# A change to a kernel

A Trainium2 kernel in raw Bass. Each change is traced through the code before it is run; then its result is given, and at the end why.

## The inputs

From the reference program:

~~~python
D_MODEL = 1024
BATCH = 1
SEQ = 256
DEPTH = 2
CHUNK = 64
Q_BLOCK = 128
ROPE_THETA = 500000.0
HEAD_DIM = 64
MLA_HEADS = 8
DIFF_HEADS = 4
FOX_HEADS = 4
D_MIX = (MLA_HEADS + DIFF_HEADS + FOX_HEADS) * HEAD_DIM
MLA_Q_RANK = 384
MLA_KV_RANK = 256
MLA_NOPE = 64
MLA_ROPE = 32
MLA_V = HEAD_DIM
DIFF_QK = HEAD_DIM // 2
DIFF_V = HEAD_DIM
DIFF_ROT = DIFF_QK // 4
DIFF_W = DIFF_HEADS * HEAD_DIM
FOX_W = FOX_HEADS * HEAD_DIM
IN_SPLITS = (MLA_Q_RANK, MLA_KV_RANK, MLA_ROPE,
             DIFF_W, DIFF_W, DIFF_W,
             FOX_W, FOX_W, FOX_W, FOX_HEADS)
IN_COLS = MLA_Q_RANK + MLA_KV_RANK + MLA_ROPE + 3 * DIFF_W + 3 * FOX_W + FOX_HEADS
N_EXPERTS = 16
N_GROUPS = 4
GROUP_SIZE = N_EXPERTS // N_GROUPS
TOP_K = 2
D_EXPERT = 512
DEEPNORM_ALPHA = (2 * DEPTH) ** 0.25
DEEPNORM_BETA = (8 * DEPTH) ** -0.25
LN_EPS = 1e-5
RMS_EPS = 1e-6
NEG_INF = -1e30
F32 = jnp.float32
D_FF = 2816
FFN_RESIDUAL = 0.5
SSD_HEADS = 16
SSD_HEAD_DIM = 64
SSD_GROUPS = 2
WINDOW = 128
def setup_inputs(seed=0):
    out = dict(first_inputs(seed))
    for name, value in second_inputs(seed + 1).items():
        if name != "x":
            out[name + "_2"] = value
    return out
def setup_inputs(seed=0):
    import zlib
    import numpy as np
    out = dict(_drawn_inputs(seed))
    spreads = {}
    factors = {'mla_q_norm_g': 8.0,
     'mla_kv_norm_g': 3.213,
     'diff_lam_k1': 3.323,
     'diff_subln_g': 2.715,
     'mem_norm_2': 7.332,
     'mem_knorm_2': 8.0,
     'ssd_conv_b_2': 3.858,
     'attn_bqkv_2': 4.569,
     'attn_qnorm_2': 7.84,
     'attn_knorm_2': 8.0,
     'attn_sinks_2': 18.825,
     'attn_bo_2': 4.142,
     'xattn_norm_2': 8.0,
     'xattn_qnorm_2': 8.0}
    for name, (base, spread) in spreads.items():
        noise = np.random.default_rng([zlib.crc32(name.encode()), seed]).standard_normal(out[name].shape)
        drawn = base * np.exp(spread * noise) if base else spread * noise
        out[name] = jnp.asarray(drawn.astype(out[name].dtype))
    for name, factor in factors.items():
        out[name] = (out[name] * factor).astype(out[name].dtype)
    return out
~~~

## The kernel

This version passes the check below. Parts that the changes do not touch are left out, as marked.

~~~python
from collections import Counter, namedtuple
from dataclasses import dataclass
from contextlib import ExitStack
import math
import numpy as np
import concourse.bass as bass
from concourse import mybir
F32 = mybir.dt.float32
F32R = mybir.dt.float32r
I32 = mybir.dt.int32
ACT = mybir.ActivationFunctionType
ALU = mybir.AluOpType
AXX = mybir.AxisListType.X
D, T, DEPTH, HD = 1024, 256, 2, 64
F, NE, FE = 2816, 16, 512
CW = 2048
# ... lines 17 to 21 left out
IN_PARTS = {"cq": 384, "ckv": 256, "kr": 32, "dq": 256, "dk": 256, "dv": 256, "fq": 256, "fk": 256, "fv": 256, "ff": 4}
IN_ORDER = ("dq", "dk", "dv", "fq", "fk", "fv", "ff", "kr", "cq", "ckv")
IN_COLS = sum(IN_PARTS.values())
# ... lines 25 to 66 left out
        at, i = 64 * (h % 2) + 32 * (h // 2 % 2), h // 4
# ... lines 68 to 78 left out
    at, out = 0, {}
# ... lines 80 to 101 left out
    at = 0
# ... lines 103 to 109 left out
def plan_moving(K, N, wide=512):
    out = []
    for n0 in range(0, N, wide):
        w = min(wide, N - n0)
        per = CW // w
# ... lines 115 to 118 left out
def pack_moving(W, wide=512):
    K, N = W.shape
# ... lines 121 to 163 left out
def pack_weights(i):
    out = {}
    for l in range(DEPTH):
        at, cols = 0, {}
# ... lines 168 to 173 stand in the diff
        out[f"uq{l}"] = pack_moving(i["mla_w_uq"][l])
        out[f"ukv{l}"] = pack_moving(i["mla_w_ukv"][l])
# ... lines 176 to 250 left out
    def tick(self, *keys, sem=None, by=1):
        sem = sem or self.name
        self.n[sem] += by
        for key in keys:
            self.K.at[key] = Mark(sem, self.n[sem])
        return self.K.sem[sem], by
# ... lines 257 to 259 left out
    def need(self, *keys):
        out = []
        for key in keys:
            if key is None or self.dry:
                continue
            if isinstance(key, list):
                out += self.need(*key)
                continue
            sem, value = key if isinstance(key, Mark) else self.K.at[key]
            if value > self.seen.get(sem, 0):
                self.seen[sem] = value
                out.append((self.K.sem[sem], value))
        return out
# ... lines 273 to 285 left out
        after = Counter(c.n)
# ... lines 287 to 329 left out
def mixed(main, side, places):
    at = 0
    for place in places:
        while at < place:
            next(main)
            at += 1
        next(side)
    run(side)
    run(main)
# ... lines 339 to 351 left out
def bc(ap, axis, n):
    ap = ap.unsqueeze(axis)
    shape = list(ap.shape)
    shape[axis] = n
    return ap.broadcast_to(shape)
# ... lines 357 to 360 left out
PAIRS = [(0, 1), (2, 3)]
# ... lines 362 to 369 left out
class Kernel:
# ... lines 371 to 386 left out
        self.maskr = sb("maskr", 640, F32R)
        self.identr = self.maskr[:, 0:128]
# ... lines 389 to 393 left out
        self.bank = [ctx.enter_context(nc.psum_tensor(f"bank{i}", [128, 512], F32)) for i in range(8)]
# ... lines 395 to 397 left out
        self.at = {}
        self.ident = self.c("ident")
        self.zto = self.c("zto")
        self.tri, self.ones = self.zto[:, 128:256], self.zto[:, 256:384]
        self.lam = self.small[:, 0:8]
# ... lines 403 to 427 left out
    def room(self, at, n, count=None):
        if count is None:
            return self.scr[:, at:at + n]
        return [self.scr[:, at + i * n:at + (i + 1) * n] for i in range(count)]
# ... lines 432 to 434 left out
        name, at, n = self.chunks[i]
# ... lines 436 to 472 left out
    def moving_pe(self, t, c, S, name, Kd, N, ready, free, src=None, turned=False, pairs=PAIRS, wide=512, quarters=None):
# ... lines 474 to 522 left out
    def pair_pe(self, t, c, S, name, f, bank, ready, free, turned=False):
# ... lines 524 to 560 left out
    def turn_pe(self, t, c, S, tag, src, kts, ready, free, b0=4, strip=None):
# ... lines 562 to 572 left out
    def turn_act(self, a, c, S, tag, kts, scale=None, free=None, hi=None, b0=4):
        hi = self.thi if hi is None else hi
        for n, k0 in enumerate(range(0, kts, 2)):
# ... lines 576 to 582 left out
            else:
                for j in range(kk):
                    a.activation(hi[:, (k0 + j) * T:(k0 + j + 1) * T], bank[:, j * T:(j + 1) * T], ACT.Copy,
                                 scale=self.vec(scale, k0 + j)).then_inc(*c.tick((S, tag, "hi", n)))
    def turn_dve(self, v, c, S, tag, kts, scale=None, free=None, hi=None, lo=None, b0=4):
# ... lines 588 to 605 left out
    def turned(S, tag, kts=8):
# ... lines 607 to 622 left out
        for tt in range(2):
# ... lines 624 to 628 left out
        for tt in range(2):
# ... lines 630 to 642 left out
        for tt in range(2):
# ... lines 644 to 667 left out
        for tt in range(2):
            self.rms_act(a, c, S, ("n", tt), src[tt], 1, D, ready[tt], 64 + 8 * tt, junk)
    def rms_x_dve(self, v, c, S, src, out):
        for tt in range(2):
# ... lines 672 to 677 left out
        for tt in range(2):
# ... lines 679 to 686 left out
    def heads_pe(self, t, c, S, tag, src, n, width, ready, banks, free):
        for m, part in enumerate(self.blocks(n)):
            bank = self.bank[banks[m % len(banks)]]
            for w in c.need(ready, (S, tag, "ev", m - len(banks)) if m >= len(banks) else free[m]):
                t.wait_ge(*w)
            for j, (i, tt) in enumerate(part):
                ins = t.transpose(bank[0:width, j * 128:(j + 1) * 128], src(tt, i), self.ident)
            ins.then_inc(*c.tick((S, tag, "tp", m)))
    def heads_act(self, a, c, S, tag, n, width, dst, banks, p0=0, free=None):
        for m, part in enumerate(self.blocks(n)):
            if m % 2 == 0:
                for w in c.need((S, tag, "tp", m), free):
                    a.wait_ge(*w)
                i0 = part[0][0] * T
                a.activation(dst[p0:p0 + width, i0:i0 + len(part) * 128],
                             self.bank[banks[m % len(banks)]][0:width, :len(part) * 128], ACT.Copy).then_inc(
                    *c.tick((S, tag, "ev", m)))
    def heads_dve(self, v, c, S, tag, n, width, dst, banks, p0=0, free=None):
        for m, part in enumerate(self.blocks(n)):
            if m % 2:
                for w in c.need((S, tag, "tp", m), free):
                    v.wait_ge(*w)
                i0 = part[0][0] * T
                v.tensor_copy(dst[p0:p0 + width, i0:i0 + len(part) * 128],
                              self.bank[banks[m % len(banks)]][0:width, :len(part) * 128]).then_inc(
# ... lines 712 to 717 stand in the diff
            for p in range(4):
                order.append((u, p))
                yield
            order.append((u, 4))
        order = []
        interleave([one(u) for u in range(n)], 2)
        return order
    def attention_pe(self, t, c, S, units, ready, free, sc, pt, lean=False, order=None):
        for u, p in order or self.parts(len(units)):
            unit = units[u]
            H, nk = len(unit["heads"]), unit["nk"]
            per, nt, dv = 512 // nk, nk // 128, unit["dv"]
            if p == 0:
                for w in c.need(unit.get("ready", ready), (S, "o" if lean else "exp", u - 2) if u > 1 else free[u]):
                    t.wait_ge(*w)
                if "banked" in unit:
                    m = unit["banked"](t, [self.bank[b] for b in PAIRS[u % 2]], unit["heads"])
                for j in range(H if "scores" in unit else 0):
                    bank = self.bank[PAIRS[u % 2][j // per]]
                    if "mask" in unit and j % per == 0:
                        hb = min(per, H - j)
                        t.matmul(bank[:, :hb * nk], self.identr, bc(unit["mask"], 1, hb), start=True, stop=False)
                    m = unit["scores"](t, bank[:, (j % per) * nk:(j % per + 1) * nk], unit["heads"][j],
                                       j % per == per - 1 or j == H - 1)
                m.then_inc(*c.tick((S, "scores", u)))
            elif p == 3:
                for n in range(H * nt // 4):
                    prior = [(S, "pt", w, n) for w in range(u) if units[w]["nb"] > n][-1:]
                    for w in c.need((S, "exp", u), prior or free[2]):
                        t.wait_ge(*w)
                    for q in range(4):
                        at = (4 * n + q) * 128
                        m = t.transpose(self.bank[4 + n][:, q * 128:(q + 1) * 128], sc[u % 2][:, at:at + 128], self.ident)
                    m.then_inc(*c.tick((S, "pT", u, n)))
            elif p == 4:
                hp = 512 // dv
                for i in range((H + hp - 1) // hp):
                    hb = min(hp, H - i * hp)
                    if lean:
                        bank, prior = self.bank[PAIRS[u % 2][i]], None
                    else:
                        bank = self.bank[6 + (u + i) % 2]
                        prior = [(S, "o", u - 1), (S, "o", u - 2) if u > 1 else None] if u else free[3]
                    for w in c.need([(S, "pt", u, n) for n in range(H * nt // 4)], prior):
                        t.wait_ge(*w)
                    for j in range(i * hp, i * hp + hb):
                        for k in range(nt):
                            m = t.matmul(bank[:, (j - i * hp) * dv:(j - i * hp + 1) * dv],
                                         pt[u % 2][:, (j * nt + k) * 128:(j * nt + k + 1) * 128],
                                         unit["v"](j, k), start=(k == 0), stop=(k == nt - 1))
                    m.then_inc(*c.tick((S, "pv", u, i)))
            yield
    def attention_dve(self, v, c, S, units, pt, st2=None, lean=False, order=None):
        for u, p in order or self.parts(len(units)):
            unit = units[u]
            H, nk = len(unit["heads"]), unit["nk"]
            per, nt, dv, scale = 512 // nk, nk // 128, unit["dv"], unit["scale"]
            c0 = 96 + 80 * (u % 2)
            m, s, x, b = (self.st[:, c0 + 16 * i:c0 + 16 * i + H] for i in range(4))
            if p == 1:
                for i in range((H + per - 1) // per):
                    hb = min(per, H - i * per)
                    for w in c.need((S, "scores", u), (S, "o", u - 2) if u > 1 else None):
# ... lines 781 to 785 left out
                if "shift" in unit:
                    v.scalar_tensor_tensor(m, m, scale, unit["shift"], ALU.mult, ALU.add).then_inc(*c.tick())
                    for w in c.need(c.last):
                        v.wait_ge(*w)
                    v.tensor_tensor(b, unit["shift"], m, ALU.subtract).then_inc(*c.tick((S, "bias", u)))
                elif "sink" in unit:
                    v.scalar_tensor_tensor(r3(m, H // 2), r3(m, H // 2), scale, unit["sink"], ALU.mult, ALU.max).then_inc(
# ... lines 793 to 795 left out
                    v.tensor_tensor(r3(x, H // 2), unit["sink"], r3(m, H // 2), ALU.subtract).then_inc(*c.tick())
                    v.tensor_scalar(b, m, -1.0, None, ALU.mult).then_inc(*c.tick((S, "bias", u)))
                else:
                    v.tensor_scalar(b, m, -scale, None, ALU.mult).then_inc(*c.tick((S, "bias", u)))
            elif p == 3:
# ... lines 801 to 807 left out
                if "lam" in unit:
                    for w in c.need(c.last):
                        v.wait_ge(*w)
                    v.tensor_scalar(s[:, 1:H:2], s[:, 1:H:2], unit["lam"], None, ALU.mult).then_inc(*c.tick())
# ... lines 812 to 816 left out
            elif p == 4:
                hp = 512 // dv
                for i in range((H + hp - 1) // hp):
# ... lines 820 to 824 left out
                    if "lam" in unit:
# ... lines 826 to 829 left out
                        v.tensor_tensor(r3(unit["out"], dv), o8[:, 0:hb:2, :], o8[:, 1:hb:2, :], ALU.subtract).then_inc(
# ... lines 831 to 834 left out
                    else:
                        v.tensor_tensor(r3(unit["out"], dv)[:, i * hp:i * hp + hb, :], ps, rr, ALU.mult).then_inc(
                            *c.tick((S, "o", u)))
            yield
    def attention_act(self, a, c, S, units, sc, pt, order=None):
        for u, p in order or self.parts(len(units)):
            unit = units[u]
            H, nk, scale = len(unit["heads"]), unit["nk"], unit["scale"]
            per, nt = 512 // nk, nk // 128
            c0 = 96 + 80 * (u % 2)
            s, x, b = (self.st[:, c0 + 16 * i:c0 + 16 * i + H] for i in (1, 2, 3))
            if p == 2:
                for j in range(H):
                    for w in c.need((S, "bias", u), [(S, "pT", u - 2, n) for n in range(units[u - 2]["nb"])] if u > 1 else None):
# ... lines 849 to 854 left out
            elif p == 3:
                for w in c.need((S, "pT", u, 0), (S, "o", u - 2) if u > 1 else None):
                    a.wait_ge(*w)
                a.activation(pt[u % 2][:, 0:512], self.bank[4][:, :], ACT.Copy).then_inc(*c.tick((S, "pt", u, 0)))
            yield
    def gated_pe(self, t, c, S, name, plan, ready, turned, free4, free0, aside=None, quad=False):
# ... lines 861 to 897 left out
    def gated_act(self, a, c, S, name, plan, at, gate=False, aside=None, quad=False, factor=None):
# ... lines 899 to 916 left out
    def gated_pool(self, g, c, S, plan, at, gate, aside=None):
# ... lines 918 to 925 left out
    def gated_dve(self, v, c, S, name, plan, at, gate=False, aside=None, quad=False, factor=None):
# ... lines 927 to 939 left out
                        v.tensor_copy(factor.row, self.bank[0][:, :T]).then_inc(*c.tick((S, "row")))
# ... lines 941 to 955 left out
    def add_dve(self, v, c, S, name, pair_turn, bias=None, split=True):
# ... lines 957 to 961 left out
        for tt in range(2):
# ... lines 963 to 975 left out
    def xs(S):
        return [(S, "x", 0), (S, "x", 1)]
    def half_squares_act(self, a, c, S, before, junk):
        for tt in range(2):
# ... lines 980 to 997 left out
        for tt in range(2):
# ... lines 999 to 1007 left out
        for tt in range(2):
# ... lines 1009 to 1029 left out
        for tt in range(2):
# ... lines 1031 to 1036 left out
        xs = self.mixer_rooms()["y"]
        for tt in range(2):
# ... lines 1039 to 1051 left out
    def mixer_rooms(self):
        q_at = 2 * IN_COLS
        at = q_at + 4096
        proj = self.room(0, IN_COLS, 2)
# ... lines 1056 to 1062 stand in the diff
        R["o_mla"] = self.room(q_at, 512, 2)
        R["o_diff"] = [self.gb_[:, 1152 + 256 * tt:1408 + 256 * tt] for tt in range(2)]
        R["o_fox"] = [self.col(proj, tt, "fq") for tt in range(2)]
        return R
    @staticmethod
    def col(proj, tt, n):
        return proj[tt][:, IN_AT[n]:IN_AT[n] + IN_PARTS[n]]
    def mixer_units(self, l, S):
        R = self.mixer_rooms()
# ... lines 1072 to 1106 stand in the diff
    PLAN = [(0, 0), None, (0, 1), (1, 0), None, (0, 2), (1, 1), None, (0, 3), (1, 2), None, (0, 4), (1, 3), None, (1, 4), None,
            (2, 0), None, (2, 1), (3, 0), None, (2, 2), (3, 1), None,
            (2, 3), None, (3, 2), (2, 4), None, (3, 3), (4, 0), None, (4, 1), None, None, (3, 4), (4, 2), (4, 3), None,
# ... lines 1110 to 1113 left out
        for tt in range(2):
            self.rms_act(a, c, S, ("dn", tt), o[tt], 4, 64, (S, "o", 2), 80 + 8 * tt, self.gb_[:, 1088:1152])
    def diff_means_dve(self, v, c, S):
        for tt in range(2):
            self.rms_dve(v, c, S, ("dn", tt), 4, 64, 1e-6, 80 + 8 * tt)
    def diff_pow(self, g, c, S):
        for tt in range(2):
            self.rms_pool(g, c, S, ("dn", tt), 4, 80 + 8 * tt)
    def diff_scaled_dve(self, v, c, l, S, o):
        lam_init = 0.8 - 0.6 * math.exp(-0.3 * l)
        for tt in range(2):
# ... lines 1125 to 1127 left out
            v.tensor_tensor(x, x, bc(self.st[:, col + 4:col + 8], 2, 64), ALU.mult).then_inc(*c.tick())
# ... lines 1129 to 1132 left out
    def mixer_pe(self, t, c, l):
        S, (before, ln, src) = f"mix{l}", self.before_mixer(l)
        R = self.mixer_rooms()
        proj, q, kf = R["proj"], R["q"], R["kf"]
        col = lambda tt, i: self.col(proj, tt, i)
        wi_a, wi_b, wi_c, uq, ukv, wo_b, wo_a = (f"{n}{l}" for n in ("wi_a", "wi_b", "wi_c", "uq", "ukv", "wo_b", "wo_a"))
        ev = lambda name, turn: [(S, name, "ev", turn, tt) for tt in range(2)]
        for w in c.need("const" if l == 0 else joined(before)):
            t.wait_ge(*w)
        self.ln_turn_pe(t, c, S, "x", before, src, [None] * 4)
# ... lines 1143 to 1162 stand in the diff
            t.matmul(self.bank[6][:, 0:4], self.tri, lf[0], start=True, stop=True)
            t.matmul(self.bank[6][:, 4:8], self.ones, lf[0], start=True, stop=False)
            t.matmul(self.bank[6][:, 4:8], self.tri, lf[1], start=False, stop=True).then_inc(*c.tick((S, "cums")))
# ... lines 1166 to 1182 left out
            self.turn_pe(t, c, S, "ob", None, 4, [(S, "dn", 0), (S, "dn", 1), (S, "o", 4)], self.heads(S, "hk", 8)[2:], b0=6,
                         strip=lambda tt, k: R["o_diff" if k < 2 else "o_fox"][tt][:, k % 2 * 128:k % 2 * 128 + 128])
# ... lines 1185 to 1191 stand in the diff
        wo = self.moving_pe(t, c, S, wo_a, 512, D, self.turned(S, "oa", 4), [[(S, "o", 6)] * 2, [(S, "o", 7)] * 2], turned=True,
                            quarters=512)
# ... lines 1194 to 1197 left out
        for tt in range(2):
# ... lines 1199 to 1205 left out
        for tt in range(2):
# ... lines 1207 to 1209 left out
    def mixer_act(self, a, c, l):
        S, (before, ln, src) = f"mix{l}", self.before_mixer(l)
        R = self.mixer_rooms()
        proj, q, kf, qT, kT = (R[n] for n in ("proj", "q", "kf", "qT", "kT"))
        wi_a, wi_b, wi_c, uq, ukv, wo_b, wo_a = (f"{n}{l}" for n in ("wi_a", "wi_b", "wi_c", "uq", "ukv", "wo_b", "wo_a"))
# ... lines 1215 to 1217 left out
        for n in range(4):
# ... lines 1219 to 1225 left out
            a.activation(self.thi[:, n * 512:(n + 1) * 512], xT[n // 2][:, n % 2 * 512:n % 2 * 512 + 512], ACT.Copy).then_inc(
                *c.tick((S, "x", "hi", n)))
        if l == 0:
            for w in c.need("masks"):
                a.wait_ge(*w)
            a.activation(self.maskr[:, :], self.room(2 * D, 640), ACT.Copy).then_inc(*c.tick())
        def proj_in(name, n_cols, c0):
            for turn, n0, w, full in self.pieces(c, name, D, n_cols):
                self.split_act(a, c)
                if full:
                    for x in c.need((S, name, "mm", turn, 0)):
                        a.wait_ge(*x)
                    a.activation(proj[0][:, c0 + n0:c0 + n0 + w], self.bank[(6 if c0 else PAIRS[turn][0])][:, :w],
                                 ACT.Copy).then_inc(*c.tick((S, name, "ev", turn, 0)))
# ... lines 1240 to 1244 left out
        for i, _ in enumerate(proj_in(wi_a, 1024, 0)):
            if i == 0:
                for w in c.need((S, "lam0")):
                    a.wait_ge(*w)
                a.activation(self.lam[:, 0:2], self.lam[:, 0:2], ACT.Exp).then_inc(*c.tick((S, "lam1")))
                if l == 0:
# ... lines 1251 to 1253 left out
                    a.activation(self.sin, att[:, 128:168], ACT.Sin).then_inc(*c.tick("sin"))
                    for w in c.need((S, "angle2")):
# ... lines 1256 to 1271 stand in the diff
            a.activation(both, both, ACT.Abs).then_inc(*c.tick())
            for w in c.need(c.last):
                a.wait_ge(*w)
            a.activation(both, both, ACT.Exp, scale=-1.0).then_inc(*c.tick())
# ... lines 1276 to 1284 left out
            for turn, n0, w, full in self.pieces(c, uq, 384, 768):
                self.split_act(a, c)
                for tt in range(2):
                    for x in c.need((S, uq, "mm", turn, tt)):
                        a.wait_ge(*x)
                    a.activation(q[tt][:, n0:n0 + w], self.bank[6 + tt][:, :w], ACT.Copy).then_inc(*c.tick((S, uq, "ev", turn, tt)))
# ... lines 1291 to 1293 left out
            for turn, n0, w, full in self.pieces(c, ukv, 256, 1024):
                self.split_act(a, c)
                for tt in range(2):
                    h0 = n0 // 128
                    for x in c.need((S, ukv, "mm", turn, tt), (S, "kroped")):
                        a.wait_ge(*x)
                    a.activation(r3(kf[tt], 96)[:, h0:h0 + 4, 0:64], r3(self.bank[6 + tt][:, :w], 128)[:, :, 0:64],
                                 ACT.Copy).then_inc(*c.tick((S, ukv, "k", turn, tt)))
# ... lines 1302 to 1349 left out
        for tt in range(2):
# ... lines 1351 to 1380 left out
    def mixer_dve(self, v, c, l):
        S, (before, ln, src) = f"mix{l}", self.before_mixer(l)
        R = self.mixer_rooms()
        proj, q, kf, vv, qT, kT, y = (R[n] for n in ("proj", "q", "kf", "v", "qT", "kT", "y"))
        col = lambda tt, i: self.col(proj, tt, i)
        row = lambda n: self.row("mla", n)
        wi_a, wi_b, wi_c, uq, ukv, wo_b, wo_a = (f"{n}{l}" for n in ("wi_a", "wi_b", "wi_c", "uq", "ukv", "wo_b", "wo_a"))
# ... lines 1388 to 1422 left out
        for i, _ in enumerate(proj_in(wi_a, 1024, 0)):
            if i == 0:
                lam, prod = self.lam, R["att"][3][:, 0:64]
# ... lines 1426 to 1431 left out
                v.tensor_reduce(lam[:, 0:2], r3(prod, 32), AXX, ALU.add).then_inc(*c.tick((S, "lam0")))
                for w in c.need((S, "lam1")):
                    v.wait_ge(*w)
                v.tensor_tensor(lam[:, 2:3], lam[:, 0:1], lam[:, 1:2], ALU.subtract).then_inc(*c.tick())
                for w in c.need(c.last):
                    v.wait_ge(*w)
                v.tensor_scalar(lam[:, 2:3], lam[:, 2:3], lam_init, None, ALU.add).then_inc(*c.tick())
                if l == 0:
                    self.rotations_dve(v, c, S, R["att"][2])
            if i == 1:
                for tt in range(2):
                    _, _, cd, sd = rot[tt]
# ... lines 1444 to 1453 stand in the diff
            for i, _ in enumerate(proj_in(wi_b, 1024, 1024)):
                if i == 0:
                    self.ln_x(v, c, before, src, 1, "ln_in" if l == 0 else (before, "ln"))
                if i == 3:
# ... lines 1458 to 1461 left out
                    for w in c.need(c.last):
                        v.wait_ge(*w)
# ... lines 1464 to 1471 stand in the diff
                for w in c.need((S, "lln")):
                    v.wait_ge(*w)
# ... lines 1474 to 1476 left out
                for tt in range(2):
                    v.tensor_scalar(r3(R["lb"][tt], 128), bc(lf[tt], 2, 128), -8.0, None, ALU.mult).then_inc(*c.tick((S, "lb")))
# ... lines 1479 to 1482 left out
            v.tensor_copy(self.st[:, 8:16], self.bank[6][:, 0:8]).then_inc(*c.tick((S, "cum")))
            self.turn_dve(v, c, S, "q", 3, hi=self.ahi, lo=self.alo, b0=6)
            scaled(1, "ckv", "kvg", 72)
            for tt in range(2):
# ... lines 1487 to 1490 left out
                v.tensor_copy(r3(kf[tt], 96)[:, :, 64:96], bc(col(tt, "kr"), 1, 8)).then_inc(*c.tick((S, "kroped")))
# ... lines 1492 to 1497 left out
            for turn, n0, w, full in self.pieces(c, ukv, 256, 1024):
# ... lines 1499 to 1504 left out
                for tt in range(2):
                    h0 = n0 // 128
# ... lines 1507 to 1557 left out
        S = f"mix{l}"
        R = self.mixer_rooms()
        for i, at in ((0, 64), (1, 72)):
# ... lines 1561 to 1570 left out
        v.tensor_scalar(st[:, 16:17], st[:, 12:13], st[:, 15:16], -1.0, ALU.mult, ALU.mult).then_inc(*c.tick((S, "shift", tt)))
# ... lines 1572 to 1575 left out
        a.activation(src[tt], src[tt], ACT.Identity, bias=st[:, 16:17], scale=st[:, 15:16]).then_inc(
            *c.tick((S, "scaled", tt)))
    def router_gains_dve(self, v, c, l):
        S, R = f"moe{l}", self.moe_rooms(l)
# ... lines 1580 to 1586 left out
        S, R = f"moe{l}", self.moe_rooms(l)
# ... lines 1588 to 1593 left out
        S, R = f"moe{l}", self.moe_rooms(l)
# ... lines 1595 to 1600 left out
        S, M = f"moe{l}", f"mix{l}"
# ... lines 1602 to 1613 left out
        S, R = f"moe{l}", self.moe_rooms(l)
        for w in c.need((S, "yT", "tp", n)):
            e.wait_ge(*w)
        dst, src = R["xT"][:, n * 512:(n + 1) * 512], self.bank[4 + n][:, :]
# ... lines 1618 to 1622 left out
        S, R, M = f"moe{l}", self.moe_rooms(l), f"mix{l}"
# ... lines 1624 to 1632 left out
        R = {"es": self.room(0, 2048), "xT": self.room(2048, 8 * T), "mm": self.room(4096, D, 2)}
# ... lines 1634 to 1655 left out
        S, R = f"moe{l}", self.moe_rooms(l)
# ... lines 1657 to 1672 left out
        S, R = f"moe{l}", self.moe_rooms(l)
# ... lines 1674 to 1677 left out
        for tt in range(2):
# ... lines 1679 to 1702 left out
        S, R = f"moe{l}", self.moe_rooms(l)
# ... lines 1704 to 1728 left out
        S, R = f"moe{l}", self.moe_rooms(l)
# ... lines 1730 to 1745 left out
        for tt in range(2):
# ... lines 1747 to 1756 left out
        b4, pairs = r3(bi, 4), R["pairs"]
# ... lines 1758 to 1769 left out
        for tt in range(2):
# ... lines 1771 to 1780 left out
        place, cnt, bk = self.st[:, 0:2], g3[:, 8:9], self.bank[2]
# ... lines 1782 to 1793 left out
        v.tensor_reduce(place, r3(g4[:, 0:8], 4), AXX, ALU.add).then_inc(*c.tick((S, "place")))
# ... lines 1795 to 1809 left out
        for tt in range(2):
# ... lines 1811 to 1830 left out
        S, R = f"moe{l}", self.moe_rooms(l)
# ... lines 1832 to 1842 left out
        S, R = f"moe{l}", self.moe_rooms(l)
# ... lines 1844 to 1873 left out
        S, R = f"moe{l}", self.moe_rooms(l)
# ... lines 1875 to 1877 left out
        for tt in range(2):
# ... lines 1879 to 1892 left out
        S, R = f"moe{l}", self.moe_rooms(l)
# ... lines 1894 to 1897 left out
        S, R = f"moe{l}", self.moe_rooms(l)
# ... lines 1899 to 1911 left out
        for tt in range(2):
# ... lines 1913 to 1922 left out
        S, R = f"moe{l}", self.moe_rooms(l)
# ... lines 1924 to 1929 left out
        S, R = f"moe{l}", self.moe_rooms(l)
# ... lines 1931 to 1947 left out
        for tt in range(2):
# ... lines 1949 to 2018 left out
        S, R = f"moe{l}", self.moe_rooms(l)
# ... lines 2020 to 2056 left out
        S, R = f"moe{l}", self.moe_rooms(l)
# ... lines 2058 to 2125 left out
        for tt in range(2):
# ... lines 2127 to 2131 left out
    FFN = {"ffn10": ("ffn1_norm0", "moe1"), "ffn20": ("ffn2_norm0", "cross0"),
# ... lines 2133 to 2144 left out
        gain, before = self.FFN[S]
        free = self.freed(before)
# ... lines 2147 to 2173 left out
        gain, before = self.FFN[S]
# ... lines 2175 to 2192 left out
        gain, before = self.FFN[S]
# ... lines 2194 to 2215 left out
        for tt in range(2):
# ... lines 2217 to 2246 left out
        S, before, wq, wo = f"cross{l}", ("ssd", "swa")[l], f"xwq{l}", f"xwo{l}"
        q, qT, P, pt = self.cross_rooms()
        free = self.freed(before)
        self.raw_turn_pe(t, c, S, before, free[4:])
        n_lo = self.turned(S, "n")
        def heads(n):
            self.heads_pe(t, c, S, ("h", n), lambda tt, i: q[tt][:, (4 * n + i) * 128:(4 * n + i + 1) * 128], 4, 128,
                          [(S, wq, "ev", n, tt) for tt in range(2)], (4 + 2 * n, 5 + 2 * n), n_lo[2 * n:2 * n + 2])
# ... lines 2255 to 2258 left out
        for tt in range(2):
# ... lines 2260 to 2268 left out
        for tt in range(2):
# ... lines 2270 to 2276 left out
        for tt in range(2):
# ... lines 2278 to 2290 left out
    def cross_act(self, a, c, l):
        S, before, wq, wo = f"cross{l}", ("ssd", "swa")[l], f"xwq{l}", f"xwo{l}"
        q, qT, P, pt = self.cross_rooms()
# ... lines 2294 to 2299 left out
        def heads(n):
            for w in c.need((S, ("h", n), "tp", 0)):
                a.wait_ge(*w)
            for i in range(2):
                a.activation(qT[:, (4 * n + i) * T:(4 * n + i + 1) * T], self.bank[4 + 2 * n][:, i * T:(i + 1) * T], ACT.Copy,
                             scale=self.vec(f"xqn{l}", i)).then_inc(*c.tick((S, ("h", n), "ev", 0)))
        for i, (turn, n0, w, full) in enumerate(self.pieces(c, wq, D, D)):
            self.split_act(a, c)
            if full:
                for tt in range(2):
                    for x in c.need((S, wq, "mm", turn, tt), (S, ("n", tt), "r")):
                        a.wait_ge(*x)
                    a.activation(q[tt][:, n0:n0 + w], self.bank[PAIRS[turn % 2][tt]][:, :w], ACT.Copy,
                                 scale=self.rstd(tt)).then_inc(
# ... lines 2314 to 2320 left out
        for tt in range(2):
# ... lines 2322 to 2329 left out
        for tt in range(2):
# ... lines 2331 to 2336 left out
    def cross_dve(self, v, c, l):
        S, before, wq, wo = f"cross{l}", ("ssd", "swa")[l], f"xwq{l}", f"xwo{l}"
        q, qT, P, pt = self.cross_rooms()
# ... lines 2340 to 2343 left out
        def heads(n):
            for w in c.need((S, ("h", n), "tp", 1)):
                v.wait_ge(*w)
            for i in range(2):
                v.tensor_scalar(qT[:, (4 * n + 2 + i) * T:(4 * n + 3 + i) * T], self.bank[5 + 2 * n][:, i * T:(i + 1) * T],
                                self.vec(f"xqn{l}", i), None, ALU.mult).then_inc(*c.tick((S, ("h", n), "ev", 1)))
# ... lines 2350 to 2357 left out
        for tt in range(2):
# ... lines 2359 to 2367 left out
        for tt in range(2):
# ... lines 2369 to 2377 left out
        for tt in range(2):
# ... lines 2379 to 2386 left out
        S = f"cross{l}"
# ... lines 2388 to 2393 left out
        R = {"qkv": self.room(0, 1536, 2), "raw": self.room(3072, 1536), "junk": self.room(3072, 64),
             "att": self.room(6144, D, 4)}
        fixed = self.round_room(4608, 1536)
        R["fixed"], R["window"], R["aliq"], R["alik"] = fixed, fixed[:, 0:256], fixed[:, 256:512], fixed[:, 512:1536]
        at = 6144 + 4096
# ... lines 2399 to 2405 left out
    def swa_units(self):
        R = self.swa_rooms()
        qkv, o = R["qkv"], R["o"]
        def scores(tt):
            nk = 128 * (tt + 1)
            per = 512 // nk
            def f(t, banks, heads):
                for b in range(2):
                    t.matmul(banks[b][:, :], self.identr, bc(R["window"][:, 256 - nk:256], 1, per), start=True, stop=False)
                for x, y in ((R["aliq"], R["alik"]), (R["qh"], self.ahi), (R["qh"], self.alo), (R["ql"], self.ahi)):
                    for j in range(per):
                        for b in range(2):
                            h = heads[b * per + j]
                            p0 = 64 * (h % 2)
                            if x is R["aliq"]:
                                x0, y0 = h // 2 % 2 * 128, h // 4 * T + 256 - nk
                            else:
                                x0, y0 = h // 2 * T + tt * 128, h // 4 * T
                            m = t.matmul(banks[b][:, j * nk:(j + 1) * nk], x[p0:p0 + 64, x0:x0 + 128],
                                         y[p0:p0 + 64, y0:y0 + nk], start=False, stop=(x is R["ql"] and j == per - 1))
                return m
            return f
        units = []
        for half in range(2):
            for tt, h0, n in ((0, 8 * half, 8), (1, 8 * half, 4), (1, 8 * half + 4, 4)):
                units.append(dict(
                    ready=[self.turned("swa", f"q{half}", 4), self.turned("swa", "k", 4), ("swa", "fixed")],
                    tt=tt, heads=[*range(h0, h0 + n, 2), *range(h0 + 1, h0 + n, 2)], nk=128 * (tt + 1), nb=n * (tt + 1) // 4, dv=64, scale=0.125,
                    banked=scores(tt), sink=even_odd(self.row("swa", "sink")[:, h0:h0 + n], 1)[:, :, :, 0],
# ... lines 2435 to 2445 left out
        at, H, col = self.SWA[n]
        return self.swa_rooms()["qkv"][tt][:, at:at + 64 * H], H, col + 32 * tt
    def swa_pe(self, t, c):
        S, before = "swa", "ffn11"
        R = self.swa_rooms()
        qkv, att, o, kd = R["qkv"], R["att"], R["o"], R["kd"]
        free = self.freed(before)
        ev = lambda name, turn: [(S, name, "ev", turn, tt) for tt in range(2)]
        qn = lambda n: [(S, "qn", n, tt) for tt in range(2)]
        two = [(6, 7)]
# ... lines 2456 to 2481 left out
    def swa_act(self, a, c):
        S, before = "swa", "ffn11"
# ... lines 2484 to 2526 left out
    def swa_dve(self, v, c):
        S, before = "swa", "ffn11"
# ... lines 2529 to 2643 left out
    def ssd_pe(self, t, c):
# ... lines 2645 to 2653 left out
        U = [(S, "U", f) for f in (2, 3, 4, 5)]
# ... lines 2655 to 3228 left out
~~~

## The check

Each version is built for the chip and then run in the instruction-level simulator with its race detector on. The run must end, and the outputs must be finite and agree with the reference within bounds. A version can fail by a data race, a semaphore race, a deadlock, NaN or inf, wrong values, a read of memory that it has not written, or a refusal by the build. The simulator fills memory that was never written with NaN and refuses most reads of bytes that still belong to an earlier tile.

## Change 1, to the kernel above

~~~diff
--- before.py
+++ after.py
@@ -168,6 +168,8 @@
         for n, w in IN_PARTS.items():
             cols[n] = i["w_in"][l][:, at:at + w]
             at += w
+        for n in ("dq", "dk"):
+            cols[n] = cols[n].reshape(D, 4, 2, 32).transpose(0, 2, 1, 3).reshape(D, 256)
         w_in = np.concatenate([cols[n] for n in IN_ORDER], axis=1)
         out[f"wi_a{l}"], out[f"wi_b{l}"] = pack_moving(w_in[:, :1024]), pack_moving(w_in[:, 1024:2048])
         out[f"wi_c{l}"] = pack_moving(w_in[:, 2048:])
@@ -712,6 +714,22 @@
                     *c.tick((S, tag, "ev", m)))
     def heads(self, S, tag, n):
         return [(S, tag, "ev", m) for m in range(len(self.blocks(n)))]
+    def strips_pe(self, t, c, S, tag, src, bank, ready, free):
+        for w in c.need(ready, free):
+            t.wait_ge(*w)
+        for s in range(2):
+            for tt in range(2):
+                m = t.transpose(self.bank[bank][:, s * T + tt * 128:s * T + tt * 128 + 128],
+                                src(tt)[:, s * 128:(s + 1) * 128], self.ident)
+        m.then_inc(*c.tick((S, tag, "tp")))
+    def strips_act(self, a, c, S, tag, dst, bank, free=None):
+        for w in c.need((S, tag, "tp"), free):
+            a.wait_ge(*w)
+        a.activation(dst[:, 0:2 * T], self.bank[bank][:, :], ACT.Copy).then_inc(*c.tick((S, tag, "ev")))
+    def strips_dve(self, v, c, S, tag, dst, bank, free=None):
+        for w in c.need((S, tag, "tp"), free):
+            v.wait_ge(*w)
+        v.tensor_copy(dst[:, 0:2 * T], self.bank[bank][:, :]).then_inc(*c.tick((S, tag, "ev")))
     @staticmethod
     def parts(n):
         def one(u):
@@ -1056,7 +1074,7 @@
         R = {"proj": proj, "q": self.room(q_at, 768, 2), "kf": self.room(q_at + 1536, 768, 2),
              "v": self.room(q_at + 3072, 512, 2), "att": self.room(at, 1024, 4),
              "qT": self.room(at + 4096, 8 * T), "kT": self.room(at + 6144, 8 * T),
-             "fqT": self.room(at + 8192, 4 * T), "fkT": self.room(at + 9216, 4 * T), "y": self.room(at + 8192, D, 2)}
+             "fqT": self.room(at + 8192, 2 * T), "fkT": self.room(at + 9216, 2 * T), "y": self.room(at + 8192, D, 2)}
         R["rt"] = [R["att"][1][:, 0:512], R["att"][1][:, 512:1024]]
         R["rt_late"] = [self.gb_[:, 1664:1920], self.room(at + 10240, 256)]
         R["lb"] = [proj[tt][:, 0:512] for tt in range(2)]
@@ -1072,35 +1090,50 @@
         qT, kT, fqT, fkT, lb = (R[n] for n in ("qT", "kT", "fqT", "fkT", "lb"))
         col = lambda tt, i: self.col(R["proj"], tt, i)
         cum = [self.st[:, 8:12], self.st[:, 12:16]]
-        def unit(tt, heads, out, m, kT_, qT_, p0, p1, **kw):
+        def unit(tt, heads, out, m, kT_, qT_, place, **kw):
             nk = 128 * (tt + 1)
             two = 2 if "lam" in kw else 1
             h0, ng = heads[0] // two, len(heads) // two
+            def score(t, out, h, last):
+                p0, p1, at = place(h)
+                return t.matmul(out, qT_[p0:p1, at + tt * 128:at + tt * 128 + 128], kT_[p0:p1, at:at + nk],
+                                start=False, stop=last)
+            def paired(t, banks, heads):
+                per = 512 // nk
+                for j0 in range(0, per, 2):
+                    for b in range(2):
+                        t.matmul(banks[b][:, j0 * nk:(j0 + 2) * nk], self.identr, bc(self.maskr[:, m + 256 - nk:m + 256], 1, 2),
+                                 start=True, stop=False)
+                    for j in (j0, j0 + 1):
+                        for b in range(2):
+                            x = score(t, banks[b][:, j * nk:(j + 1) * nk], heads[b * per + j], j == j0 + 1)
+                return x
             def scores(t, out, h, last):
                 fox = kw.get("fox")
-                m = t.matmul(out, qT_[p0:p1, h * T + tt * 128:h * T + tt * 128 + 128], kT_[p0:p1, h * T:h * T + nk],
-                             start=False, stop=last and not fox)
+                m = score(t, out, h, last and not fox)
                 if fox:
                     m = t.matmul(out, lb[0][:, h * 128:(h + 1) * 128], self.zto[:, 128:128 + nk], start=False,
                                  stop=last and tt == 0)
                     if tt:
                         m = t.matmul(out, lb[1][:, h * 128:(h + 1) * 128], self.zto[:, 0:256], start=False, stop=last)
                 return m
-            return dict(tt=tt, heads=heads, nk=nk, nb=len(heads) * (tt + 1) // 4, dv=64, scores=scores,
-                        mask=self.maskr[:, m + 256 - nk:m + 256], out=out[tt][:, h0 * 64:(h0 + ng) * 64], **kw)
+            return dict(tt=tt, heads=heads, nk=nk, nb=len(heads) * (tt + 1) // 4, dv=64,
+                        **({"banked": paired} if "lam" in kw else {"scores": scores}), mask=self.maskr[:, m + 256 - nk:m + 256], out=out[tt][:, h0 * 64:(h0 + ng) * 64], **kw)
         def vals(src, h0, two=1):
             return lambda j, k: src(k)[:, (h0 + j // two) * 64:(h0 + j // two + 1) * 64]
         units = []
         for tt, hs in ((0, range(8)), (1, range(4)), (1, range(4, 8))):
-            units.append(unit(tt, list(hs), R["o_diff"], 128, kT, qT, 96, 128, scale=32 ** -0.5, lam=self.lam[:, 2:3],
-                              ready=[self.heads(S, "dq", 8), self.heads(S, "dk", 8)],
+            units.append(unit(tt, list(hs), R["o_diff"], 128, kT, qT,
+                              lambda h: (32 * (h // 2), 32 * (h // 2) + 32, h % 2 * T), scale=32 ** -0.5, lam=self.lam[:, 2:3],
+                              ready=[(S, "dq", "ev"), (S, "dk", "ev")],
                               v=vals(lambda k: col(k, "dv"), hs[0] // 2, 2)))
         for tt in (0, 1):
-            units.append(unit(tt, list(range(4)), R["o_fox"], 384, fkT, fqT, 0, 64, scale=0.125, shift=cum[tt], fox=True,
-                              ready=[self.heads(S, "fq", 4), self.heads(S, "fk", 4), (S, "cum"), (S, "lb")],
+            units.append(unit(tt, list(range(4)), R["o_fox"], 384, fkT, fqT,
+                              lambda h: (64 * (h % 2), 64 * (h % 2) + 64, h // 2 * T), scale=0.125, shift=cum[tt], fox=True,
+                              ready=[(S, "fq", "ev"), (S, "fk", "ev"), (S, "cum"), (S, "lb")],
                               v=vals(lambda k: col(k, "fv"), 0)))
         for tt, hs in ((0, range(8)), (1, range(4)), (1, range(4, 8))):
-            units.append(unit(tt, list(hs), R["o_mla"], 128, kT, qT, 0, 96, scale=96 ** -0.5,
+            units.append(unit(tt, list(hs), R["o_mla"], 128, kT, qT, lambda h: (0, 96, h * T), scale=96 ** -0.5,
                               ready=[self.heads(S, "hq", 8), self.heads(S, "hk", 8)],
                               v=vals(lambda k: R["v"][k], hs[0])))
         return units
@@ -1143,20 +1176,15 @@
         x = self.turned(S, "x")
         for i, _ in enumerate(self.moving_pe(t, c, S, wi_a, D, 1024, x, [(None, None)] * 2, turned=True)):
             if i == 2:
-                self.heads_pe(t, c, S, "dq", lambda tt, h: col(tt, "dq")[:, h * 32:(h + 1) * 32], 8, 32, (S, "roped"),
-                              (4, 5, 6, 7), x)
-            if i == 3:
-                self.heads_pe(t, c, S, "dk", lambda tt, h: col(tt, "dk")[:, h * 32:(h + 1) * 32], 8, 32, (S, "roped"),
-                              (4, 5, 6, 7), self.heads(S, "dq", 8))
-        dk, two = self.heads(S, "dk", 8), [(6, 7)]
+                self.strips_pe(t, c, S, "dq", lambda tt: col(tt, "dq"), 4, (S, "roped"), x)
+                self.strips_pe(t, c, S, "dk", lambda tt: col(tt, "dk"), 5, (S, "roped"), None)
+        two = [(6, 7)]
         def side():
-            yield from self.moving_pe(t, c, S, wi_b, D, 1024, x, [dk[2:4]], pairs=two)
-            self.heads_pe(t, c, S, "fq", lambda tt, h: col(tt, "fq")[:, h * 64:(h + 1) * 64], 4, 64, ev(wi_a, 1),
-                          (6, 7), ev(wi_b, 1))
-            self.heads_pe(t, c, S, "fk", lambda tt, h: col(tt, "fk")[:, h * 64:(h + 1) * 64], 4, 64, ev(wi_b, 0),
-                          (6, 7), self.heads(S, "fq", 4))
-            yield
-            yield from self.moving_pe(t, c, S, wi_c, D, IN_COLS - 2048, x, [self.heads(S, "fk", 4)], pairs=two)
+            yield from self.moving_pe(t, c, S, wi_b, D, 1024, x, [[x[3], x[3]]], pairs=two)
+            self.strips_pe(t, c, S, "fq", lambda tt: col(tt, "fq"), 6, ev(wi_a, 1), ev(wi_b, 1)[0:1])
+            self.strips_pe(t, c, S, "fk", lambda tt: col(tt, "fk"), 7, ev(wi_b, 0), ev(wi_b, 1)[1:2])
+            yield
+            yield from self.moving_pe(t, c, S, wi_c, D, IN_COLS - 2048, x, [[(S, "fq", "ev"), (S, "fk", "ev")]], pairs=two)
             for w in c.need((S, "lf"), ev(wi_c, 0)):
                 t.wait_ge(*w)
             lf = [self.st[:, 0:4], self.st[:, 4:8]]
@@ -1185,7 +1213,8 @@
             yield
             ob = self.turned(S, "ob", 4)
             yield from self.moving_pe(t, c, S, wo_b, 512, D, ob, [ob], (self.thi[:, 4 * T:], self.tlo[:, 4 * T:]), pairs=two, quarters=0)
-        mixed(self.attention_pe(t, c, S, self.mixer_units(l, S), None, [ev(wi_a, 0), ev(wi_a, 1), dk[0:2]],
+        mixed(self.attention_pe(t, c, S, self.mixer_units(l, S), None, [ev(wi_a, 0), ev(wi_a, 1),
+                                                                                [(S, "dq", "ev"), (S, "dk", "ev")]],
                                 R["att"][0:2], R["att"][2:4], lean=True, order=self.ORDER), side(), self.BESIDE)
         c.end((S, "att"))
         self.turn_pe(t, c, S, "oa", lambda tt: R["o_mla"][tt], 4, (S, "o", 7), ev(wo_b, 1), b0=6)
@@ -1256,16 +1285,13 @@
                         a.wait_ge(*w)
                     a.activation(self.cos, att[:, 0:40], ACT.Sin).then_inc(*c.tick("cos"))
             if i == 2:
-                self.heads_act(a, c, S, "dq", 8, 32, qT, (4, 5, 6, 7), p0=96)
-            if i == 3:
-                self.heads_act(a, c, S, "dk", 8, 32, kT, (4, 5, 6, 7), p0=96)
+                self.strips_act(a, c, S, "dq", qT, 4)
         def side():
             for i, _ in enumerate(proj_in(wi_b, 1024, 1024)):
                 if i == 3:
                     squares(0, "cq", 384, [lambda tt: (S, wi_b, "ev", 1, tt)], 64)
                 yield
-            self.heads_act(a, c, S, "fq", 4, 64, R["fqT"], (6, 7), free=self.xs(before))
-            self.heads_act(a, c, S, "fk", 4, 64, R["fkT"], (6, 7))
+            self.strips_act(a, c, S, "fq", R["fqT"], 6, free=self.xs(before))
             both = self.st[:, 0:8]
             for w in c.need((S, "lmin")):
                 a.wait_ge(*w)
@@ -1444,10 +1470,8 @@
                     self.rope(v, c, R["rt"], r3(col(tt, "dq"), 32)[:, :, 0:8], 8, 4, cd, sd, ["cos", "sin", (S, wi_a, "ev", 0, 0)])
                     self.rope(v, c, R["rt"], r3(col(tt, "dk"), 32)[:, :, 0:8], 8, 4, cd, sd, None, (S, "roped"))
             if i == 2:
-                self.heads_dve(v, c, S, "dq", 8, 32, qT, (4, 5, 6, 7), p0=96)
+                self.strips_dve(v, c, S, "dk", kT, 5)
                 self.ln_x(v, c, before, src, 0, "ln_in" if l == 0 else (before, "ln"))
-            if i == 3:
-                self.heads_dve(v, c, S, "dk", 8, 32, kT, (4, 5, 6, 7), p0=96)
         def side():
             lf = [self.st[:, 0:4], self.st[:, 4:8]]
             both, tmp = self.st[:, 0:8], self.st[:, 16:24]
@@ -1464,8 +1488,7 @@
                     v.tensor_scalar(tmp, both, 0.0, None, ALU.min).then_inc(*c.tick((S, "lmin")))
                     means(0, 384, 64)
                 yield
-            self.heads_dve(v, c, S, "fq", 4, 64, R["fqT"], (6, 7))
-            self.heads_dve(v, c, S, "fk", 4, 64, R["fkT"], (6, 7))
+            self.strips_dve(v, c, S, "fk", R["fkT"], 7)
             scaled(0, "cq", "qg", 64)
             yield
             for _ in proj_in(wi_c, IN_COLS - 2048, 2048):
~~~

### Trace

1. The diff in order.
 - pack_weights: dq and dk columns regrouped from (4,2,32) to (2,4,32).
 - strips_pe/act/dve: four 128x128 transposes fill one bank, one copy moves it to `dst[:, 0:512]`.
 - fqT, fkT: 4T becomes 2T columns.
 - mixer_units: `place(h)` gives partitions and column; diff units use `banked`.
 - mixer_pe: dq bank 4, dk bank 5, fq bank 6, fk bank 7; free lists of wi_b, wi_c and attention change.
 - mixer_act: copies dq, fq. mixer_dve: copies dk, fk; dk moves from i==3 to i==2.

2. Does the regrouping match `place`? The old head h was columns 32h, and lam scales odd entries of `s`, so h = 2g + s. After the transpose, half s of group g stands at column 128s + 32g. A strip puts that on partitions 32g, columns sT + 128tt. `place` for h=0 gives 0:32, column 0; h=5 gives 64:96, column 256; h=7 gives 96:128, column 256. All match. Rope works on `r3(col, 32)[:, :, 0:8]`, eight alike blocks of 32, so permuting blocks is harmless. For fox, h=3 is column 192: strip 1, row 64, giving 64:128 at T. It matches.

3. Does `paired` put heads where the softmax expects them? Unit 0 has nk=128, per=4: bank b, slot j holds `heads[b*4+j]`. The old rule was bank j//per, slot j%per, the same map. Unit 1 has nk=256, per=2: bank 0 holds heads 0,1 and bank 1 holds 2,3. Unit 2 holds 4,5 and 6,7. The name `m` in `paired` is never assigned there (`x` is used), so the mask offset is 128. In `scores`, `m` is local and no mask is read. attention_pe runs zero per-head trips for want of `"scores"`, and the returned last matmul carries the tick.

4. Does a second `start=True` in a bank spoil the first pair? In unit 0, slots 0 and 1 are finished before the mask of slots 2 and 3 is issued. The Trainium skill's PSUM page says the first matmul's flag clears written bits over the whole bank, not data. Slots 0 and 1 take no further matmul. Slots 2 and 3 get mask overwritten, then scores added. The sums stand.

5. Can two row tiles write one bank at once? The PSUM page says that raises a collision. Unit 0, j0=0: bank 0 takes row 0 for heads 0 and 1, bank 1 takes row 64 for heads 4 and 5. Then comes a 128-row mask matmul into each bank, then rows 32 and 96. Units 1 and 2 have a single row tile per bank (0/32, then 64/96). In fox, head 0 uses rows 0:64, then `lb[0]` is a 128-row matmul, then head 1 uses 64:128; with tt=1 two full matmuls stand between. A full-height matmul separates every change of row tile, using all row groups. Start partitions 0, 32, 64 and 96 are legal, and both operands share p0.

6. Are qT and kT still free of the MLA heads? Formerly diff used partitions 96:128 and MLA 0:96. Now strips cover 0:128, columns 0:512, and MLA later writes 0:96 over all 2048 columns. Does hq or hk overwrite diff operands before unit 2 reads them? In PLAN six None entries precede (2,0). Side trips: wi_b has per=4, so 2 chunks for each of 2 turns, 4 yields; strips one yield; wi_c has 164 columns, one chunk, one yield. That is six. The hq transposes need uq results (two more chunks) and so follow (2,0) on the PE queue. Their copies wait on a "tp" tick. The TensorE page states that matmuls complete in program order, so that tick follows all diff reads. The exact hq lines are left out, but `heads_act` and `heads_dve` show the tp wait.

7. Who writes the new rows before they are read? `a.activation(dst[:, 0:2 * T]` and `v.tensor_copy` write all 128 partitions and 512 columns. Diff reads reach at most column 256+256=512. Fox reads the same extent. The units wait on (S,"dq","ev"), (S,"dk","ev"), (S,"fq","ev") and (S,"fk","ev"), the names the helpers tick.

8. Bank reuse. Bank 4 waits `free` = all of x; bank 5 is behind the same wait on the PE queue. wi_b is given `[[x[3], x[3]]]`; bank 6 would want x[2], but the dq strips already waited for all x, closing it. fq takes bank 6 after `ev(wi_b, 1)[0:1]`, the tt=0 evacuation; fk takes bank 7 after tt=1. wi_c waits fq then fk, banks 6 and 7. Attention's free[2] waits both dq and dk evacuations, covering banks 4 and 5.

9. Source columns: fq is at 768:1024, wi_a turn 1; fk at 1024:1280, wi_b turn 0. The ready lists name both tokens. dq and dk wait on "roped", whose last tick is after both ropes.

10. Scratch overwrite: fkT lies at 17736, inside y[1], where the earlier x may still be. The fk copy on VectorE has no `free`. VectorE itself issues ln_x for tt=1 at wi_b i==0 and waits for its own `c.last` at i==3, before the fk copy. fqT keeps `free=self.xs(before)`. `lb` overwrites dq/dk columns 0:512 only after VectorE waited for the dk "tp", which also follows the dq transposes. Earlier users of kT: the dk tp lies behind PE's wait for all x copies, so writing it at i==2 gains no open reader among the printed lines.

11. Deadlock: at i==2 PE waits for "roped", which VectorE ticks at i==1; VectorE then waits for dk "tp", issued in that same PE step. In the side, VectorE evacuates wi_b turn 1 before it waits on fk. No cycle appears.

12. Weighing: indices, banks and waits agree. The riskiest new access is the MLA write over diff operands in qT and kT, closed by PE order and the `(S, tag, "tp", m)` wait; next is the change of row tile in one bank, closed by the full-height mask or `lb` matmul. The forecast is a pass, with residual doubt in the omitted lines.

Verdict before the run: it passes the check (chance of passing: 85 in 100).

### Result

The version failed with a data race.

~~~text
PsumBankConflict: PSUM bank conflict (core 0): PE WRITE(bank0) and the earlier PE WRITE(bank0) both use PSUM bank 0, partitions 0-31, and nothing orders them: the earlier instruction is PE instruction #125 and engine PE is only synchronized with PE instructions through #96. PSUM collision: two Tensor Engine matmuls from different row tiles (stationary operands at SBUF partitions 0 and 32, tiling mode 32x128) write the same PSUM bank quadrant (partitions 0-127 and 0-127) without ordering. The PE array runs different row tiles of one tiling mode concurrently; on trn2 this is NRT error 1004 (PSUM_COLLISION) at 4 or more fp32 columns per matmul and silently wrong sums at 1-2 columns.
Prior Instruction I-2749 :  PE Matmult out=[dt.float32@bank0_set+128:[[512, 128], [1, 128]]] in=[dt.float32@scr_set+14920:[[19240, 32], [1, 128]], dt.float32@scr_set+12872:[[19240, 32], [1, 128]]] start_tensor_calc=False stop_tensor_calc=True tile_size=(32, 128) tile_position=(0, 0) 
Current Instruction I-2753 :  PE Matmult out=[dt.float32@bank0_set+256:[[512, 128], [1, 128]]] in=[dt.float32@scr_set+630344:[[19240, 32], [1, 128]], dt.float32@scr_set+628296:[[19240, 32], [1, 128]]] start_tensor_calc=False stop_tensor_calc=False tile_size=(32, 128) tile_position=(32, 0) 
~~~

## Trying a fix

The message names two writes to bank 0: I-2749, stationary operand at partition 0, and I-2753, at partition 32, with no ordering between them. In `paired`, unit 0 has `per` = 4. Head 1 ends the pair `j0` = 0 in bank 0. After head 5 and two masks, head 2 uses rows 32:64 in bank 0. The new `place` brought this in; the full-height mask between is queue order, not a completion wait. Bank 1 repeats it with rows 64 and 96. Fox slips likewise: heads 0 and 1 use rows 0:64 and 64:128 in one bank, with only `lb` matmuls between. The repair can order each change of row tile within a bank. A tick on the preceding matmul, awaited by PE, supplies that and keeps the packed strips and the bank layout.

~~~diff
--- before.py
+++ after.py
@@ -1086,5 +1086,5 @@
     def col(proj, tt, n):
         return proj[tt][:, IN_AT[n]:IN_AT[n] + IN_PARTS[n]]
-    def mixer_units(self, l, S):
+    def mixer_units(self, l, S, c=None):
         R = self.mixer_rooms()
         qT, kT, fqT, fkT, lb = (R[n] for n in ("qT", "kT", "fqT", "fkT", "lb"))
@@ -1102,4 +1102,8 @@
                 per = 512 // nk
                 for j0 in range(0, per, 2):
+                    if j0:
+                        x.then_inc(*c.tick())
+                        for w in c.need(c.last):
+                            t.wait_ge(*w)
                     for b in range(2):
                         t.matmul(banks[b][:, j0 * nk:(j0 + 2) * nk], self.identr, bc(self.maskr[:, m + 256 - nk:m + 256], 1, 2),
@@ -1117,4 +1121,8 @@
                     if tt:
                         m = t.matmul(out, lb[1][:, h * 128:(h + 1) * 128], self.zto[:, 0:256], start=False, stop=last)
+                    if not last:
+                        m.then_inc(*c.tick())
+                        for w in c.need(c.last):
+                            t.wait_ge(*w)
                 return m
             return dict(tt=tt, heads=heads, nk=nk, nb=len(heads) * (tt + 1) // 4, dv=64,
@@ -1214,5 +1222,5 @@
             ob = self.turned(S, "ob", 4)
             yield from self.moving_pe(t, c, S, wo_b, 512, D, ob, [ob], (self.thi[:, 4 * T:], self.tlo[:, 4 * T:]), pairs=two, quarters=0)
-        mixed(self.attention_pe(t, c, S, self.mixer_units(l, S), None, [ev(wi_a, 0), ev(wi_a, 1),
+        mixed(self.attention_pe(t, c, S, self.mixer_units(l, S, c), None, [ev(wi_a, 0), ev(wi_a, 1),
                                                                                 [(S, "dq", "ev"), (S, "dk", "ev")]],
                                 R["att"][0:2], R["att"][2:4], lean=True, order=self.ORDER), side(), self.BESIDE)
~~~

PE now waits for the first pair's last matmul before unit 0 changes rows, and for each Fox head before the next in its bank. That adds five ticks per layer: one for diff, three for Fox at `tt` = 0, one at `tt` = 1. No matmul gets two increments, since the returned one stays unticked. Each wait follows its own producer, so no cycle arises. Doubt remains over `c.last` on PE and races hidden behind this first error. Chance of passing: 82 in 100.

The patched version passed the check.

The run confirms that the two PE waits satisfy the check; the patched version was not run on a chip. They cure the fault with real order and keep the packed strips. In `paired` the tick sits on head 5's matmul; matmuls complete in program order, so the wait also covers head 1's write to bank 0. Fox at `tt` = 1 ticks twice, after heads 0 and 2, so six ticks per layer are added, not the forecast's "five ticks per layer" with "one at `tt` = 1". The Fox waits were not tested alone.

## Why change 1 failed

The Trainium skill's PSUM page gives the deciding rule: different row tiles may not write one bank at the same time, and software must synchronize them. Before the change each unit kept one row range: 96:128, 0:64 or 0:96.

Chip: the page measured collisions between row tiles of one tiling mode. Whether the full-height matmuls in between already prevent the overlap was not run, so harm is unclear.

The trace in hindsight. Step 5 asked the right question, found the change of rows within a bank, and closed it with "A full-height matmul separates every change of row tile, using all row groups." That was assumed to order the tiles. Program order of starts and completions does not by itself exclude overlap, and the printed `paired` held no `wait_ge` and no tick between its two trips.

The same sentence closed Fox, which the check would likely have reported next; no run shows it alone. The patched version orders those changes as well.

Step 12 repeated the false closure. Step 4's reasoning on the written bits and step 6's count of six None entries before (2,0) hold on recount.

To carry over. When a change spreads small-K matmul operands over several partition groups, list the row tile of every write into each PSUM bank. Where the tile changes between matmuls of one tiling mode in the same bank quadrant, give the tiles separate banks or require an explicit drain or a semaphore wait of PE that covers the earlier tile's matmul; a full-height matmul between them is not shown to be an ordering.
